# Feed-forward stage: more seven-product steps in the first gate/up pair and in the first-part down projections, with the activation sums scheduled earlier

A Trainium2 kernel in raw Bass, reviewed for correctness before it was run.

## The reference

~~~python
import jax, jax.numpy as jnp
from jax import lax
import numpy as np
D_MODEL = 2048
BATCH = 1
SEQ = 256
DEPTH = 1
N_HEADS = 16
HEAD_DIM = 128
D_ATTN = N_HEADS * HEAD_DIM
MOBA_BLOCK = 256
MOBA_TOPK = 3
Q_CHUNK = 16
ROPE_THETA = 500000.0
ROT_DIM = HEAD_DIM // 4
D_RNN = 2048
N_RNN_BLOCKS = 16
RNN_BLOCK = D_RNN // N_RNN_BLOCKS
CONV_WIDTH = 4
LRU_C = 8.0
MEM_LEN = 256
MEM_HEADS = 4
MEM_HEAD_DIM = 128
D_MEM = MEM_HEADS * MEM_HEAD_DIM
D_FF = -(-8 * D_MODEL // (3 * 256)) * 256
IN_WIDTH = 2 * D_RNN + 3 * D_ATTN + 2 * D_MODEL
RMS_EPS = 1e-6
NEG_INF = -1e30
kernel_name = "hawk_moba_gated_hybrid"
def rmsnorm(x, g):
    xf = x.astype(jnp.float32)
    y = xf * lax.rsqrt(jnp.mean(xf * xf, axis=-1, keepdims=True) + RMS_EPS)
    return (y * g.astype(jnp.float32)).astype(x.dtype)
def partial_rope(x, positions):
    half = ROT_DIM // 2
    inv_freq = jnp.power(ROPE_THETA, -jnp.arange(half, dtype=jnp.float32) / half)
    ang = positions.astype(jnp.float32)[..., None] * inv_freq
    cos = jnp.cos(ang)[:, :, None, :]
    sin = jnp.sin(ang)[:, :, None, :]
    xf = x.astype(jnp.float32)
    x1 = xf[..., :half]
    x2 = xf[..., half:ROT_DIM]
    out = jnp.concatenate([x1 * cos - x2 * sin, x2 * cos + x1 * sin, xf[..., ROT_DIM:]], axis=-1)
    return out.astype(x.dtype)
def causal_depthwise_conv(x, w, b):
    y = lax.conv_general_dilated(
        x, w[:, None, :].astype(x.dtype), window_strides=(1,),
        padding=[(CONV_WIDTH - 1, 0)], dimension_numbers=("NWC", "WIO", "NWC"),
        feature_group_count=x.shape[-1])
    return y + b.astype(x.dtype)
def rg_lru(x, w_a, b_a, w_i, b_i, lam):
    B, S, _ = x.shape
    xb = x.reshape(B, S, N_RNN_BLOCKS, RNN_BLOCK)
    r = jax.nn.sigmoid(jnp.einsum('bsnk,nkj->bsnj', xb, w_a, preferred_element_type=jnp.float32)
                       .reshape(B, S, D_RNN) + b_a.astype(jnp.float32))
    i = jax.nn.sigmoid(jnp.einsum('bsnk,nkj->bsnj', xb, w_i, preferred_element_type=jnp.float32)
                       .reshape(B, S, D_RNN) + b_i.astype(jnp.float32))
    log_a = -LRU_C * r * jax.nn.softplus(-lam.astype(jnp.float32))
    a = jnp.exp(log_a)
    u = jnp.sqrt(-jnp.expm1(2.0 * log_a)) * (i * x.astype(jnp.float32))
    def combine(left, right):
        a1, b1 = left
        a2, b2 = right
        return a1 * a2, a2 * b1 + b2
    _, h = lax.associative_scan(combine, (a, u), axis=1)
    return h.astype(x.dtype)
def moba_attention(q, k, v):
    B, H, S, dh = q.shape
    nb = -(-S // MOBA_BLOCK)
    s_pad = nb * MOBA_BLOCK
    k_sel = min(MOBA_TOPK, nb)
    scale = dh ** -0.5
    pad = ((0, 0), (0, 0), (0, s_pad - S), (0, 0))
    kp = jnp.pad(k, pad)
    vp = jnp.pad(v, pad)
    k_blocks = kp.reshape(B, H, nb, MOBA_BLOCK, dh)
    v_blocks = vp.reshape(B, H, nb, MOBA_BLOCK, dh)
    k_mean = jnp.mean(k_blocks.astype(jnp.float32), axis=3)
    q_blk = jnp.arange(S) // MOBA_BLOCK
    gate = jnp.einsum('bhsd,bhnd->bhsn', q.astype(jnp.float32), k_mean)
    past = jnp.arange(nb)[None, :] < q_blk[:, None]
    gate = jnp.where(past, gate, -jnp.inf)
    _, sel_idx = lax.top_k(gate, k_sel)
    bi = jnp.arange(B)[:, None, None, None]
    hi = jnp.arange(H)[None, :, None, None]
    sel_width = k_sel * MOBA_BLOCK
    def chunk(c):
        start = c * Q_CHUNK
        qc = lax.dynamic_slice_in_dim(q, start, Q_CHUNK, axis=2)
        idx = lax.dynamic_slice_in_dim(sel_idx, start, Q_CHUNK, axis=2)
        pos = start + jnp.arange(Q_CHUNK)
        n_past = pos // MOBA_BLOCK
        valid = jnp.arange(k_sel)[None, :] < n_past[:, None]
        kg = k_blocks[bi, hi, idx]
        vg = v_blocks[bi, hi, idx]
        s_sel = jnp.einsum('bhqd,bhqnkd->bhqnk', qc, kg, preferred_element_type=jnp.float32) * scale
        s_sel = jnp.where(valid[None, None, :, :, None], s_sel, NEG_INF)
        own_start = (start // MOBA_BLOCK) * MOBA_BLOCK
        ko = lax.dynamic_slice_in_dim(kp, own_start, MOBA_BLOCK, axis=2)
        vo = lax.dynamic_slice_in_dim(vp, own_start, MOBA_BLOCK, axis=2)
        s_own = jnp.einsum('bhqd,bhkd->bhqk', qc, ko, preferred_element_type=jnp.float32) * scale
        causal = (own_start + jnp.arange(MOBA_BLOCK))[None, :] <= pos[:, None]
        s_own = jnp.where(causal[None, None], s_own, NEG_INF)
        s_all = jnp.concatenate([s_sel.reshape(B, H, Q_CHUNK, sel_width), s_own], axis=-1)
        p = jax.nn.softmax(s_all, axis=-1)
        p_sel = p[..., :sel_width].reshape(B, H, Q_CHUNK, k_sel, MOBA_BLOCK).astype(v.dtype)
        p_own = p[..., sel_width:].astype(v.dtype)
        o = (jnp.einsum('bhqnk,bhqnkd->bhqd', p_sel, vg, preferred_element_type=jnp.float32)
             + jnp.einsum('bhqk,bhkd->bhqd', p_own, vo, preferred_element_type=jnp.float32))
        return o.astype(q.dtype)
    out = lax.map(chunk, jnp.arange(S // Q_CHUNK))
    return out.transpose(1, 2, 0, 3, 4).reshape(B, H, S, dh)
def hybrid_mixer(h, positions, w_in, conv_w, conv_b, w_a, b_a, w_i, b_i, lam,
                 w_rnn_proj, w_attn_proj, w_mix_out):
    B, S, _ = h.shape
    proj = h @ w_in
    o0 = 0
    xr = proj[..., o0:o0 + D_RNN]; o0 += D_RNN
    yr = proj[..., o0:o0 + D_RNN]; o0 += D_RNN
    q = proj[..., o0:o0 + D_ATTN]; o0 += D_ATTN
    k = proj[..., o0:o0 + D_ATTN]; o0 += D_ATTN
    v = proj[..., o0:o0 + D_ATTN]; o0 += D_ATTN
    g_rnn = proj[..., o0:o0 + D_MODEL]; o0 += D_MODEL
    g_attn = proj[..., o0:o0 + D_MODEL]
    hr = rg_lru(causal_depthwise_conv(xr, conv_w, conv_b), w_a, b_a, w_i, b_i, lam)
    rnn_out = (jax.nn.gelu(yr) * hr) @ w_rnn_proj
    q = partial_rope(q.reshape(B, S, N_HEADS, HEAD_DIM), positions).transpose(0, 2, 1, 3)
    k = partial_rope(k.reshape(B, S, N_HEADS, HEAD_DIM), positions).transpose(0, 2, 1, 3)
    v = v.reshape(B, S, N_HEADS, HEAD_DIM).transpose(0, 2, 1, 3)
    o = moba_attention(q, k, v).transpose(0, 2, 1, 3).reshape(B, S, D_ATTN)
    attn_out = o @ w_attn_proj
    merged = jax.nn.sigmoid(g_rnn) * rnn_out + jax.nn.sigmoid(g_attn) * attn_out
    return merged @ w_mix_out
def memory_cross_attention(h, mem_n, w_q, w_kv, w_o):
    B, S, _ = h.shape
    M = mem_n.shape[1]
    q = (h @ w_q).reshape(B, S, MEM_HEADS, MEM_HEAD_DIM)
    kv = mem_n @ w_kv
    k = kv[..., :D_MEM].reshape(B, M, MEM_HEADS, MEM_HEAD_DIM)
    v = kv[..., D_MEM:].reshape(B, M, MEM_HEADS, MEM_HEAD_DIM)
    s = jnp.einsum('bshd,bmhd->bhsm', q, k, preferred_element_type=jnp.float32) * (MEM_HEAD_DIM ** -0.5)
    p = jax.nn.softmax(s, axis=-1).astype(v.dtype)
    o = jnp.einsum('bhsm,bmhd->bshd', p, v)
    return o.reshape(B, S, D_MEM) @ w_o
def swiglu(h, w_gate, w_up, w_down):
    return (jax.nn.silu(h @ w_gate) * (h @ w_up)) @ w_down
def setup_inputs(seed: int = 0) -> dict:
    key = jax.random.key(seed)
    ks = jax.random.split(key, 32)
    f32 = jnp.float32
    def nrm(k, shape, fan_in):
        return jax.random.normal(k, shape, f32) * (fan_in ** -0.5)
    def gain(k, shape):
        return 1.0 + 0.02 * jax.random.normal(k, shape, f32)
    def bias(k, shape):
        return 0.01 * jax.random.normal(k, shape, f32)
    L = DEPTH
    x = jax.random.normal(ks[0], (BATCH, SEQ, D_MODEL), f32)
    mem = jax.random.normal(ks[1], (BATCH, MEM_LEN, D_MODEL), f32)
    offset = jax.random.randint(ks[2], (BATCH, 1), 0, 1024, dtype=jnp.int32)
    positions = (offset + jnp.arange(SEQ, dtype=jnp.int32)[None, :]).astype(jnp.int32)
    a_init = jax.random.uniform(ks[3], (L, D_RNN), f32, 0.9, 0.999)
    lru_lambda = jnp.log(a_init) - jnp.log1p(-a_init)
    return {
        "x": x,
        "mem": mem,
        "positions": positions,
        "norm_mix_g": gain(ks[4], (L, D_MODEL)),
        "w_in": nrm(ks[5], (L, D_MODEL, IN_WIDTH), D_MODEL),
        "conv_w": nrm(ks[6], (L, CONV_WIDTH, D_RNN), CONV_WIDTH),
        "conv_b": bias(ks[7], (L, D_RNN)),
        "lru_w_a": nrm(ks[8], (L, N_RNN_BLOCKS, RNN_BLOCK, RNN_BLOCK), RNN_BLOCK),
        "lru_b_a": bias(ks[9], (L, D_RNN)),
        "lru_w_i": nrm(ks[10], (L, N_RNN_BLOCKS, RNN_BLOCK, RNN_BLOCK), RNN_BLOCK),
        "lru_b_i": bias(ks[11], (L, D_RNN)),
        "lru_lambda": lru_lambda,
        "w_rnn_proj": nrm(ks[12], (L, D_RNN, D_MODEL), D_RNN),
        "w_attn_proj": nrm(ks[13], (L, D_ATTN, D_MODEL), D_ATTN),
        "w_mix_out": nrm(ks[14], (L, D_MODEL, D_MODEL), D_MODEL),
        "norm_xq_g": gain(ks[15], (L, D_MODEL)),
        "norm_mem_g": gain(ks[16], (L, D_MODEL)),
        "w_xq": nrm(ks[17], (L, D_MODEL, D_MEM), D_MODEL),
        "w_xkv": nrm(ks[18], (L, D_MODEL, 2 * D_MEM), D_MODEL),
        "w_xo": nrm(ks[19], (L, D_MEM, D_MODEL), D_MEM),
        "norm_ffn_g": gain(ks[20], (L, D_MODEL)),
        "w_ffn_gate": nrm(ks[21], (L, D_MODEL, D_FF), D_MODEL),
        "w_ffn_up": nrm(ks[22], (L, D_MODEL, D_FF), D_MODEL),
        "w_ffn_down": nrm(ks[23], (L, D_FF, D_MODEL), D_FF),
        "norm_final_g": gain(ks[24], (D_MODEL,)),
    }
def reference(x, mem, positions, norm_mix_g, w_in, conv_w, conv_b, lru_w_a, lru_b_a,
              lru_w_i, lru_b_i, lru_lambda, w_rnn_proj, w_attn_proj, w_mix_out,
              norm_xq_g, norm_mem_g, w_xq, w_xkv, w_xo, norm_ffn_g, w_ffn_gate,
              w_ffn_up, w_ffn_down, norm_final_g):
    for l in range(DEPTH):
        h = rmsnorm(x, norm_mix_g[l])
        x = x + hybrid_mixer(h, positions, w_in[l], conv_w[l], conv_b[l], lru_w_a[l], lru_b_a[l],
                             lru_w_i[l], lru_b_i[l], lru_lambda[l], w_rnn_proj[l],
                             w_attn_proj[l], w_mix_out[l])
        h = rmsnorm(x, norm_xq_g[l])
        mem_n = rmsnorm(mem, norm_mem_g[l])
        x = x + memory_cross_attention(h, mem_n, w_xq[l], w_xkv[l], w_xo[l])
        h = rmsnorm(x, norm_ffn_g[l])
        x = x + swiglu(h, w_ffn_gate[l], w_ffn_up[l], w_ffn_down[l])
    return rmsnorm(x, norm_final_g)
_drawn_inputs = setup_inputs
def setup_inputs(seed=0):
    import zlib
    import numpy as np
    out = dict(_drawn_inputs(seed))
    spreads = {}
    factors = {'norm_mix_g': 7.397,
     'conv_b': 7.219,
     'lru_b_a': 8.0,
     'lru_b_i': 8.0,
     'norm_xq_g': 8.0,
     'norm_mem_g': 8.0,
     'norm_ffn_g': 16.387,
     'norm_final_g': 8.076}
    for name, (base, spread) in spreads.items():
        noise = np.random.default_rng([zlib.crc32(name.encode()), seed]).standard_normal(out[name].shape)
        drawn = base * np.exp(spread * noise) if base else spread * noise
        out[name] = __import__('jax').numpy.asarray(drawn.astype(out[name].dtype))
    for name, factor in factors.items():
        out[name] = (out[name] * factor).astype(out[name].dtype)
    return out
~~~

## The kernel before

This version passed the check below.

Parts that the change does not touch are left out, as marked.

~~~python
import numpy as np
import concourse.bass as bass
from concourse import mybir
from contextlib import ExitStack
F32 = mybir.dt.float32
F32R = mybir.dt.float32r
I32 = mybir.dt.int32
ALU = mybir.AluOpType
ACT = mybir.ActivationFunctionType
AX = mybir.AxisListType.X
P = 128
SEQ, D, F, MEM = 256, 2048, 5632, 256
TT = SEQ // P
GW = 512
KG = D // GW
NB = GW // P
KT = D // P
R = 4
LEAD = R
CK = 2
CG = KT // CK
WARM_UP = 4
EPS = 1e-6
ATT_SCALE = float(P) ** -0.5
FA, FB = 6, 5
ROT = 16
IN_COLS = {"xr": 0, "yr": D, "q": 2 * D, "k": 3 * D, "v": 4 * D, "g_rnn": 5 * D, "g_attn": 6 * D}
GELU_C = 0.7978845608028654
TWO_PI = 6.283185307179586
MAGIC = 12582912.0
PI_PARTS = [6.25, 0.03125, 0.0019340515136718750]
PI_PARTS.append(TWO_PI - sum(PI_PARTS))
GROUPS = []
for _j in range(KG):
    GROUPS += [("g_rnn", _j, KT), ("xr", _j, KT), ("yr", _j, KT)]
GROUPS += [("k", 0, KT)]
GROUPS += [("rnn_out", _j, KT) for _j in range(KG)]
GROUPS += [("q", 0, KT), ("v", 0, KT), ("g_attn", 0, KT)]
for _j in range(1, KG):
    GROUPS += [("k", _j, KT), ("q", _j, KT), ("v", _j, KT), ("g_attn", _j, KT)]
GROUPS += [("attn_out", _j, KT) for _j in range(KG)]
GROUPS += [("mix", _j, KT) for _j in range(KG)]
GROUPS += [("mem_k", 0, KT), ("mem_q", 0, KT), ("mem_v", 0, KT)]
GROUPS += [("cross_out", _j, NB) for _j in range(KG)]
UP_PLAN = "O0 O1 W3 O2 O4 W5 O6 O7".split()
PLAIN_UP = [f"O{_kp}" for _kp in range(CG)]
DOWN_PLAN = {("a", 0): "O0 O1 O3 O5 W2 O6 O7 W4 O8 O9 O10 O11".split(),
             ("a", 2): "O0 O1 W2 O3 O5 W4 O7 O8 W6 O9 O10 O11".split(),
             ("b", 0): "O0 O1 O3 O5 W2 O6 W4 O7 O8 O9".split()}
X_SUMS = [int(_step[1:]) for _step in UP_PLAN if _step[0] == "W"]
F_SUMS = {_part: sorted({int(_step[1:]) for (_of, _j), _plan in DOWN_PLAN.items() if _of == _part for _step in _plan if _step[0] == "W"})
          for _part in ("a", "b")}
N0, GI, END, KIND, STEPS = {}, {}, {}, {}, {}
_n = _g = 0
for _stage, _j, _tiles in GROUPS:
    N0[_stage, _j], GI[_stage, _j], END[_stage, _j] = _n, _g, _n + _tiles // CK
    _n, _g = _n + _tiles // CK, _g + 1
def steps_of(plan):
    steps = []
    for step in plan:
        kp = int(step[1:])
        steps += [("O", kp, 0), ("O", kp, 1)] if step[0] == "O" else [("A", kp, 0), ("B", kp, 1), ("C", kp, None), ("D", kp, None)]
    return steps
PLACED = []
for _part, _groups in (("a", FA), ("b", FB)):
    for _j in range(_groups):
        PLACED.append((("gate_" + _part, _j), ("up_" + _part, _j), PLAIN_UP if (_part, _j) == ("a", 0) else UP_PLAN))
    for _j in range(0, KG if _part == "a" else KG // 2, 2):
        PLACED.append((("down_" + _part, _j), ("down_" + _part, _j + 1), DOWN_PLAN[_part, _j]))
    if _part == "b":
        PLACED += [(("down_b", _j), None, None) for _j in range(KG // 2, KG)]
for _first, _second, _plan in PLACED:
    if _second is None:
        N0[_first], GI[_first], END[_first] = _n, _g, _n + FB * NB // CK
        _n, _g = _n + FB * NB // CK, _g + 1
        continue
    STEPS[_first] = steps_of(_plan)
    for _c, (_kind, _kp, _half) in enumerate(STEPS[_first]):
        KIND[_n + _c] = _kind
    N0[_first], GI[_first], GI[_second] = _n, _g, _g + 1
    _n, _g = _n + len(STEPS[_first]), _g + 2
    END[_first], END[_second] = _n - 1, _n
CHUNKS = _n
LOADED = [_n for _n in range(CHUNKS) if KIND.get(_n) not in ("C", "D")]
LOAD_OF = {_n: _load for _load, _n in enumerate(LOADED)}
SUMMED = {_kind: sorted(_n for _n in KIND if KIND[_n] == _kind) for _kind in "CD"}
SUM_OF = {_n: _w + 1 for _kind in "CD" for _w, _n in enumerate(SUMMED[_kind])}
FIRST_SUM = {_first: next((_kp for _kind, _kp, _ in _steps if _kind == "A"), None) for _first, _steps in STEPS.items()}
def last_sum(first):
    kinds = [kind for kind, _, _ in STEPS[first]]
    return len(kinds) - 1 - kinds[::-1].index("D") if "D" in kinds else None
LAST_HALVES = [slice(D - GW, D - GW // 2), slice(D - GW // 2, D)]
OUT_PARTS = [slice(0, GW), slice(GW, D - GW), slice(D - GW, D)]
CW, CB, BA, BI, LAM = 0, 4, 5, 6, 7
def build(nc, dram):
    ctx = ExitStack()
    with ctx:
        sems = {}
        def sem(name):
            if name not in sems:
                sems[name] = ctx.enter_context(nc.semaphore(name))
            return sems[name]
        K1 = 1024
        total = 207 * K1
        ctx.enter_context(nc.sbuf_tensor("arena", [P, total], mybir.dt.uint8))
        arena = nc.sbuf_base - total
        top = [0]
        def region(size):
            top[0] += size
            assert top[0] <= total
            return arena + top[0] - size
        def at(name, offset, shape, dt=F32):
            return nc.alloc_sbuf_tensor_at(name, [P] + shape, dt, offset=offset)
        def new(name, shape, dt=F32):
            size = 4 * int(np.prod(shape))
            return at(name, region((size + 31) // 32 * 32), shape, dt)
        raw = new("w_raw", [R, CK, GW])
        whi = new("w_hi", [R, CK, GW], F32R)
        wlo = new("w_lo", [R, CK, GW], F32R)
        xhi = new("x_hi", [KT, SEQ], F32R)
        xlo = new("x_lo", [KT, SEQ], F32R)
        U, V, G, S = region(32 * K1), region(32 * K1), region(16 * K1), region(16 * K1)
# ... lines 123 to 156 left out
        STAGE = [region(4 * K1), region(4 * K1)]
# ... lines 158 to 160 left out
        LW = region(8 * K1)
# ... lines 162 to 165 left out
        PAD = region(4 * NB * (4 + SEQ))
# ... lines 167 to 195 left out
        gps = [ctx.enter_context(nc.psum_tensor(f"group{p}", [P, TT, GW], F32)) for p in range(2)]
        side = [ctx.enter_context(nc.psum_tensor(f"side{p}", [P, NB, SEQ], F32)) for p in range(2)]
# ... lines 198 to 203 left out
        START = 1
# ... lines 205 to 218 left out
        def _(sync):
# ... lines 220 to 269 left out
            for part, f0, groups in (("a", 0, FA), ("b", FA, FB)):
                for j in range(groups):
                    pair(("gate_" + part, j), (dram["w_ffn_gate"], dram["w_ffn_up"]), 0, ((f0 + j) * GW,) * 2)
                for q in range(0, KG if part == "a" else KG // 2, 2):
                    pair(("down_" + part, q), (dram["w_ffn_down"],) * 2, f0 * GW, (q * GW, (q + 1) * GW))
            for q in range(KG // 2, KG):
# ... lines 276 to 282 left out
        def _(pool):
            G_ = nc.gpsimd
# ... lines 285 to 340 left out
        def _(pe):
# ... lines 342 to 362 left out
            def pair_of(first, xh, xl, sh, sl, sums):
# ... lines 364 to 366 left out
                for c, (kind, kp, half) in enumerate(steps):
# ... lines 368 to 373 left out
                    if kind == "O":
                        p = (p0, p1)[half]
                        for k in range(CK):
                            for tt, tok in enumerate((tok0, tok1)):
                                last = products(gps[p][:, tt, :], xh[:, k0 + k, tok], xl[:, k0 + k, tok], s, k,
                                                c < 2 and k == 0, c >= len(steps) - 2 and k == CK - 1)
                    else:
                        w = sums.index(kp)
                        begin, end = kp == order[0], kp == order[-1]
# ... lines 383 to 421 left out
            for j in range(KG):
                if j == 0:
                    first_chunk()
                for c in gemm_of("g_rnn", j, xhi, xlo, first=1 if j == 0 else 0):
                    if j == 0:
                        pe.wait_ge(sem("x_lo"), c + 2)
# ... lines 428 to 453 left out
            for j in range(KG):
                for c in gemm_of("rnn_out", j, vhi, vlo):
                    if j == 0 and c in (0, 6):
                        pe.wait_ge(sem("rnn_lo"), KG - 1 if c == 0 else KG)
            for j in range(KG):
                if j > 0:
# ... lines 460 to 501 left out
            for j in range(KG):
                for c in gemm_of("attn_out", j, vhi, vlo):
                    if j == 0 and c in (0, 6):
                        pe.wait_ge(sem("attn_lo"), KG - 1 if c == 0 else KG)
                    if c == 2 and j >= 1:
                        merge_T(j - 1)
            for j in range(KG):
                for c in gemm_of("mix", j, mhi, mlo):
                    if c == 2:
                        if j == 0:
                            merge_T(KG - 1)
                        else:
                            res_T("x1", GI["mix", j - 1], j - 1)
                    if c == 6 and j == 0:
# ... lines 516 to 522 left out
            pe.wait_ge(sem("x1_lo"), KG)
            for c in gemm_of("mem_q", 0, xhi, xlo):
                if c == 2:
                    wait_taken(pe, GI["mem_k", 0])
                    transpose(ktok, side[0], "ck_T_ps")
            for c in gemm_of("mem_v", 0, vhi, vlo):
                if c == 1:
                    wait_taken(pe, GI["mem_q", 0])
                    transpose(qtok, side[1], "cq_T_ps")
                if c == 2:
                    pe.wait_ge(sem("ck_T"), 1)
                    pe.wait_ge(sem("cq_T"), 1)
                    for tt in range(TT):
                        for b in range(NB):
                            last = nc.tensor.matmul(side[tt][:, b, :], qT[:, b, tt * P:(tt + 1) * P], kT[:, b, :], start=True, stop=True)
                    last.then_inc(sem("cscores"), 1)
                if c == 7:
                    pe.wait_ge(sem("cprob"), TT)
                    for m in range(MEM // P):
                        for b in range(NB):
                            for tt in range(TT):
                                last = nc.tensor.transpose(side[m][:, b, tt * P:(tt + 1) * P], cprob[:, tt, b, m * P:(m + 1) * P], ident)
                    last.then_inc(sem("cprob_T_ps"), 1)
            pe.wait_ge(sem("cprob_T0"), 1)
            pe.wait_ge(sem("cprob_T1"), 1)
            for half in range(2):
                pe.wait_ge(sem("cv0"), half + 1)
                pe.wait_ge(sem("cv1"), half + 1)
                for b in (2 * half, 2 * half + 1):
                    for m in range(MEM // P):
                        last = nc.tensor.matmul(side[half][:, b, :], vtok[:, m, b * P:(b + 1) * P], cprobT[:, m, b, :], start=m == 0, stop=m == 1)
                last.then_inc(sem("cross_o"), 1)
            for j in range(KG):
                for c in gemm_of("cross_out", j, chi, clo, NB):
                    if j == 0:
                        pe.wait_ge(sem("cross_lo"), c + 1)
                    if c == 1 and j >= 1:
                        res_T("x2", GI["cross_out", j - 1], j - 1)
            def inner_T(i):
                pe.wait_ge(sem("inner_tok"), i)
                transpose(stage[0], side[0], "inner_T")
            folds, sums_made, inners = 0, min(1, len(X_SUMS)), 0
            pe.wait_ge(sem("x2_lo"), 2)
            for part, groups in (("a", FA), ("b", FB)):
                for j in range(groups):
                    first = ("gate_" + part, j)
                    for c, kind, kp in pair_of(first, xhi, xlo, xs_hi, xs_lo, X_SUMS):
                        if c == 2 and (part, j) == ("a", 0):
                            res_T("x2", GI["cross_out", KG - 1], KG - 1)
                        if c == 3 and j > 0:
                            inners += 1
                            inner_T(inners)
                        if (part, j, kind) == ("a", 0, "O") and kp in (4, 6):
                            pe.wait_ge(sem("x2_lo"), KG - 1 if kp == 4 else KG)
                        if kind == "A" and kp == FIRST_SUM[first]:
                            pe.wait_ge(sem("sums_lo"), 1)
                            if folds:
                                pe.wait_ge(sem("folded"), folds)
                        if kind == "D" and kp == FIRST_SUM[first] and inners:
                            pe.wait_ge(sem("inner_lo"), inners)
                    if last_sum(first) is not None:
                        folds += 1
                sums_made += len(F_SUMS[part])
                for q in range(0, KG if part == "a" else KG // 2, 2):
                    for c, kind, kp in pair_of(("down_" + part, q), inner_hi, inner_lo, fs_hi, fs_lo, F_SUMS[part]):
                        if c == 3 and q == 0:
                            inners += 1
                            inner_T(inners)
                        if kind == "A" and kp == FIRST_SUM["down_" + part, q]:
                            pe.wait_ge(sem("sums_lo"), sums_made)
                            pe.wait_ge(sem("inner_lo"), inners)
                            if folds:
                                pe.wait_ge(sem("folded"), folds)
                    if last_sum(("down_" + part, q)) is not None:
                        folds += 1
            for c in gemm_of("down_b", KG // 2, inner_hi, inner_lo, FB * NB):
                pass
            n, tiles = N0["down_b", KG - 1], FB * NB
            p, before = buf_of(GI["down_b", KG - 1])
            held = tiles // CK - R
            for c in range(held):
                if c == 0:
                    pe.wait_ge(taken[p], START + before)
                s, used = slot_of(n + c)
                pe.wait_ge(w_ready[s], START + used + 1)
                for k in range(CK):
                    kt = c * CK + k
                    for tt in range(TT):
                        tok = slice(tt * P, (tt + 1) * P)
                        nc.tensor.matmul(gps[p][:, tt, :], inner_hi[:, kt, tok], whi[:, s, k, :], start=kt == 0, stop=False)
                        nc.tensor.matmul(gps[p][:, tt, :], inner_hi[:, kt, tok], wlo[:, s, k, :], start=False, stop=False)
                        last = nc.tensor.matmul(gps[p][:, tt, :], inner_lo[:, kt, tok], whi[:, s, k, :], start=False, stop=False)
                last.then_inc(w_used[s], 1)
            for tt in range(TT):
                tok = slice(tt * P, (tt + 1) * P)
                for c in range(held, tiles // CK):
                    s, used = slot_of(n + c)
                    if tt == 0:
                        pe.wait_ge(w_ready[s], START + used + 1)
                    for k in range(CK):
                        kt = c * CK + k
                        nc.tensor.matmul(gps[p][:, tt, :], inner_hi[:, kt, tok], whi[:, s, k, :], start=False, stop=False)
                        nc.tensor.matmul(gps[p][:, tt, :], inner_hi[:, kt, tok], wlo[:, s, k, :], start=False, stop=False)
                        last = nc.tensor.matmul(gps[p][:, tt, :], inner_lo[:, kt, tok], whi[:, s, k, :], start=False, stop=kt == tiles - 1)
                last.then_inc(sem("last_product"), 1)
        @block.scalar
        def _(act):
            def splits(n, count):
                for c in range(count):
                    yield c
                    m = n + c + LEAD
                    if m < CHUNKS:
                        s, used = slot_of(m)
                        if m in LOAD_OF:
                            r, turn = raw_of(m)
                            src = raw[:, r]
                            act.wait_ge(raw_full[r], 16 * (turn + 1))
                        else:
                            src = w_sums[:, "CD".index(KIND[m])]
                            act.wait_ge(sem("sum_" + KIND[m]), SUM_OF[m])
                        ks = slice(1, 2) if KIND.get(m) == "B" else slice(0, CK)
                        act.wait_ge(w_used[s], START + used)
                        nc.scalar.activation(whi[:, s, ks], src[:, ks], ACT.Copy).then_inc(hi_ready[s], 1)
# ... lines 646 to 722 left out
            for j in range(KG):
                for c in splits(N0["g_rnn", j], CG):
                    if j == 0:
                        if c < R:
                            x_hi(R + c)
                        else:
                            q = slice((c - R) * NB, (c - R + 1) * NB)
                            nc.scalar.activation(x_sq[:, q, :], xT_in[:, q, :], ACT.Square).then_inc(sem("x_squared"), 1)
                        if c == 5:
                            act.dma_start(consts[:, :], dram["consts"]).then_inc(sem("consts_loaded"), 16)
                            act.dma_start(pos_i[:, :], dram["positions"].rearrange("(t p) -> p t", p=P), allow_slow_non_contiguous=True)\
                                .then_inc(sem("consts_loaded"), 16)
                    else:
                        rnn_tail(c, j - 1)
                for c in splits(N0["xr", j], CG):
                    if j == 0 and c == 5:
                        act.wait_ge(sem("x_sums"), 1)
                        nc.scalar.activation(ss["x"][:, :], side[1][:, 0, 0:TT], ACT.Copy, scale=1.0 / D).then_inc(sem("x_mean"), 1)
                    if c == (6 if j == 0 else 0):
                        if j == 0:
                            act.wait_ge(sem("rstd_x"), 1)
# ... lines 744 to 831 left out
            for j in range(KG):
                for c in splits(N0["mix", j], CG):
                    if c == 2:
                        if j == 0:
                            merge_hi(KG - 1)
                            act.dma_start(memT_in[:, :, :], dram["mem_T"]).then_inc(sem("memT_loaded"), 16)
                        else:
                            gained_hi(side[(j - 1) % 2], 1, xhi, j - 1, "x1_T", j, "x1_hi")
                            squares(xres, "x1", j - 1)
# ... lines 841 to 856 left out
                if c == 1:
                    copy(qT[:, :, :], side[1][:, :, :], "cq_T_ps", 1, "cq_T")
                if c in (3, 4):
                    tt = c - 3
                    act.wait_ge(sem("cneg_max"), tt + 1)
                    for b in range(NB):
                        last = nc.scalar.activation(cprob[:, tt, b, :], side[tt][:, b, :], ACT.Exp, scale=ATT_SCALE,
                                                    bias=nmax[:, tt, b:b + 1], accum_out=psum_[:, tt, b:b + 1])
                    last.then_inc(sem("cprob_exp"), 1)
                if c == 7:
                    act.wait_ge(sem("cprob_T_ps"), 1)
                    nc.scalar.activation(cprobT[:, 0], side[0][:, :, :], ACT.Copy).then_inc(sem("cprob_T0"), 1)
                    wait_product(act, END["mem_v", 0])
                    for half in (slice(0, GW // 2), slice(GW // 2, GW)):
                        nc.scalar.activation(vtok[:, 0, half], gps[buf_of(GI["mem_v", 0])[0]][:, 0, half], ACT.Copy, scale=rstd["mem"][:, 0:1])\
                            .then_inc(sem("cv0"), 1)
                    for half in range(2):
                        two = slice(2 * half, 2 * half + 2)
                        act.wait_ge(sem("cross_o"), half + 1)
                        nc.scalar.activation(chi[:, two, :], side[half][:, two, :], ACT.Copy).then_inc(sem("cross_hi"), 1)
            for j in range(KG):
                for c in splits(N0["cross_out", j], 2):
                    if c == 1 and j >= 1:
                        gained_hi(side[(j - 1) % 2], 3, xhi, j - 1, "x2_T", j, "x2_hi")
                        squares(xres, "x2", j - 1)
            made = [0, 0, 0]
            def gate_tanh(first):
                wait_taken(act, GI[first])
                for tt in range(TT):
                    last = nc.scalar.activation(silu[:, tt, :], fold[:, 0, tt, :], ACT.Tanh, scale=hrstd["x2"][:, tt:tt + 1])
                last.then_inc(sem("tanh"), 1)
            def inner_split(kt0, summed):
                made[0] += 1
                act.wait_ge(sem("inner_T"), made[0])
                if summed:
                    nc.scalar.activation(f_in[:, :, :], side[0][:, 0:CK, :], ACT.Copy)
                nc.scalar.activation(inner_hi[:, kt0:kt0 + NB, :], side[0][:, :, :], ACT.Copy).then_inc(sem("inner_hi"), 1)
            def sums_hi(dst, src):
                made[1] += 1
                act.wait_ge(sem("sums"), made[1])
                nc.scalar.activation(dst, src, ACT.Copy).then_inc(sem("sums_hi"), 1)
            def first_fold(first, c):
                if last_sum(first) is not None and c == last_sum(first) + 1:
                    wait_product(act, N0[first] + c)
                    nc.scalar.activation(fold[:, 0, 0, :], P1, ACT.Copy).then_inc(sem("fold_copied"), 1)
            for part, groups in (("a", FA), ("b", FB)):
                for j in range(groups):
                    first = ("gate_" + part, j)
                    summed = 2 * (j - 1) in F_SUMS[part]
                    for c in splits(N0[first], len(STEPS[first])):
                        first_fold(first, c)
                        if (part, j) == ("a", 0):
                            if c == 2:
                                gained_hi(side[1], 3, xhi, KG - 1, "x2_T", KG, "x2_hi")
                                squares(xres, "x2", KG - 1)
                            if c == 7 and X_SUMS:
                                sums_hi(xs_hi[:, :, :, :], x_sum[:, :, :, :])
                        if j > 0:
                            if c == 0:
                                gate_tanh(("gate_" + part, j - 1))
                            if c == 3:
                                inner_split((j - 1) * NB, summed)
                            if c == 5 and summed:
                                sums_hi(fs_hi[:, F_SUMS[part].index(2 * (j - 1))], f_sum[:, :, :])
                for q in range(0, KG if part == "a" else KG // 2, 2):
                    first = ("down_" + part, q)
                    for c in splits(N0[first], len(STEPS[first])):
                        first_fold(first, c)
                        if c == 0 and q == 0:
                            gate_tanh(("gate_" + part, groups - 1))
                        if c == 3 and q == 0:
                            inner_split((groups - 1) * NB, False)
            for q in range(KG // 2, KG):
                for c in splits(N0["down_b", q], FB * 2):
                    if c == 1:
                        wait_taken(act, GI["down_b", q - 1])
                        squares(xres, "x3", 0 if q == KG // 2 else KG - 2)
                    if c == 3 and q == KG // 2:
                        squares(xres, "x3", 1)
            act.wait_ge(sem("squared"), squared[0])
            act.wait_ge(sem("gained"), KG - 1)
            for tt in range(TT):
                for h, cols in enumerate(LAST_HALVES):
                    act.wait_ge(sem("last_added"), tt * 2 + h + 1)
                    nc.scalar.activation(junk[:, tt, cols.start - (D - GW):cols.stop - (D - GW)], xres[:, tt, cols], ACT.Square,
                                         accum_out=ss["x3"][:, tt, KG - 1 + h:KG + h]).then_inc(sem("last_squared"), 1)
                act.wait_ge(sem("rstd_x3"), tt + 1)
                cols = OUT_PARTS[1]
                nc.scalar.activation(xres[:, tt, cols], xres[:, tt, cols], ACT.Copy, scale=rstd["x3"][:, tt:tt + 1]).then_inc(sem("out_middle"), 1)
                act.wait_ge(sem("out_middle"), tt + 1)
                act.dma_start(dram["out"][tt * P:(tt + 1) * P, cols], xres[:, tt, cols]).then_inc(sem("out_stored"), 16)
        @block.vector
        def _(dve):
            V_ = nc.vector
            for signal in (*w_ready, *taken):
                dve.sem_inc(signal, START)
            def splits(n, count):
                for c in range(count):
                    yield c
                    m = n + c + LEAD
                    if m < CHUNKS:
                        s, used = slot_of(m)
                        if KIND.get(m) == "A":
                            weight_sums(m)
                        ks = slice(1, 2) if KIND.get(m) == "B" else slice(0, CK)
                        src = raw[:, raw_of(m)[0]] if m in LOAD_OF else w_sums[:, "CD".index(KIND[m])]
                        dve.wait_ge(hi_ready[s], used + 1)
                        V_.tensor_tensor(wlo[:, s, ks], src[:, ks], whi[:, s, ks].bitcast(F32), ALU.subtract).then_inc(w_ready[s], 1)
            tiles = raw[:, :, :, :].rearrange("p s k n -> p (s k) n")
            def weight_sums(m):
                for half in range(2):
# ... lines 968 to 999 left out
            ORDER = {"x1": 1, "x2": 2, "x3": 3}
# ... lines 1001 to 1202 left out
            for j in range(KG):
                for c in splits(N0["mix", j], CG):
                    if c == 3:
                        if j == 0:
                            merge_lo(KG - 1)
                        else:
                            gained_lo(side[(j - 1) % 2], 1, xhi, xlo, j - 1, "x1")
                    if c == 6:
# ... lines 1211 to 1253 left out
            def sums_of(dst, src):
                A11, A21, A12, A22 = src[..., 0, 0:P], src[..., 0, P:2 * P], src[..., 1, 0:P], src[..., 1, P:2 * P]
                then(V_.tensor_tensor(dst[..., 0, :], A21, A22, ALU.subtract))
                V_.tensor_tensor(dst[..., 2, :], A21, A11, ALU.subtract)
                then(V_.tensor_tensor(dst[..., 1, :], A11, dst[..., 0, :], ALU.subtract))
                V_.tensor_tensor(dst[..., 3, :], A12, dst[..., 1, :], ALU.subtract).then_inc(sem("sums"), 1)
            def sums_lo(dst, src, hi):
                made[2] += 1
                dve.wait_ge(sem("sums_hi"), made[2])
                V_.tensor_tensor(dst, src, hi.bitcast(F32), ALU.subtract).then_inc(sem("sums_lo"), 1)
            def gate_silu():
                made[0] += 1
                dve.wait_ge(sem("tanh"), made[0])
                marks["silu"] = marked(V_.scalar_tensor_tensor(silu[:, :, :], silu[:, :, :], 1.0, fold[:, 0], ALU.add, ALU.mult))
            def inner_tok():
                dve.wait_ge(sem("vector_chain"), marks["silu"])
                for tt in range(TT):
                    last = V_.scalar_tensor_tensor(stage[0][:, tt, :], fold[:, 1, tt, :], silu_scale[:, tt:tt + 1], silu[:, tt, :], ALU.mult, ALU.mult)
                last.then_inc(sem("inner_tok"), 1)
            def inner_rest(kt0):
                made[1] += 1
                dve.wait_ge(sem("inner_hi"), made[1])
                V_.tensor_tensor(inner_lo[:, kt0:kt0 + NB, :], side[0][:, :, :], inner_hi[:, kt0:kt0 + NB, :].bitcast(F32), ALU.subtract)\
                    .then_inc(sem("inner_lo"), 1)
            def fold_rest(first, c):
                at_ = last_sum(first)
                if at_ is not None and c == at_ + 1:
                    made[3] += 1
                    dve.wait_ge(sem("fold_copied"), made[3])
                    wait_product(dve, N0[first] + c)
                    then(V_.tensor_tensor(fold[:, 1, 0, :], fold[:, 0, 0, :], P6, ALU.subtract))
                    then(V_.tensor_tensor(fold[:, 0, 1, :], fold[:, 1, 0, :], P7, ALU.subtract))
                if at_ is not None and c == at_ + 2:
                    V_.tensor_tensor(fold[:, 1, 1, :], Q5, fold[:, 0, 1, :], ALU.subtract)
                    then(V_.tensor_tensor(fold[:, 1, 0, :], Q5, fold[:, 1, 0, :], ALU.subtract))
                    dve.sem_inc(sem("folded"), 1)
            def join(first, half, end):
                p, _ = buf_of(GI[first] + half)
                wait_product(dve, end)
                if last_sum(first) is None:
                    V_.tensor_copy(fold[:, half], gps[p][:, :, :]).then_inc(taken[p], 1)
                else:
                    V_.tensor_tensor(fold[:, half], fold[:, half], gps[p][:, :, :], ALU.add).then_inc(taken[p], 1)
            for part, groups in (("a", FA), ("b", FB)):
                for j in range(groups):
                    first = ("gate_" + part, j)
                    summed = 2 * (j - 1) in F_SUMS[part]
                    count = len(STEPS[first])
                    for c in splits(N0[first], count):
                        fold_rest(first, c)
                        if (part, j) == ("a", 0):
                            if c == 3:
                                gained_lo(side[1], 3, xhi, xlo, KG - 1, "x2")
                                variance("x2")
                                halve("x2")
                            if c == 6 and X_SUMS:
                                picked = [x[:, :, :].rearrange("p (j b) t -> p j b t", b=NB)[:, 1:3, 2:4, :].bitcast(F32) for x in (xhi, xlo)]
                                then(V_.tensor_tensor(both[:, :, :, :], picked[0], picked[1], ALU.add))
                                sums_of(x_sum, both)
                            if c == 9 and X_SUMS:
                                sums_lo(xs_lo[:, :, :, :], x_sum[:, :, :, :], xs_hi[:, :, :, :])
                        if j > 0:
                            if c == 0:
                                gate_silu()
                                inner_tok()
                            if c == 3:
                                inner_rest((j - 1) * NB)
                            if c == 4 and summed:
                                sums_of(f_sum, f_in)
                            if c == 6 and summed:
                                w = F_SUMS[part].index(2 * (j - 1))
                                sums_lo(fs_lo[:, w], f_sum[:, :, :], fs_hi[:, w])
                        if c == count - 2:
                            join(first, 0, END[first])
                        if c == count - 1:
                            join(first, 1, END["up_" + part, j])
                for q in range(0, KG if part == "a" else KG // 2, 2):
                    first = ("down_" + part, q)
                    count = len(STEPS[first])
                    for c in splits(N0[first], count):
                        fold_rest(first, c)
                        if c == 0 and q == 0:
                            gate_silu()
                            inner_tok()
                        if c == 3 and q == 0:
                            inner_rest((groups - 1) * NB)
                        if last_sum(first) is not None and c in (last_sum(first) + 3, last_sum(first) + 4):
                            tt = c - last_sum(first) - 3
                            cols = xres[:, tt, q * GW:(q + 2) * GW].rearrange("p (h n) -> p h n", h=2)
                            then(V_.tensor_tensor(cols, cols, fold[:, :, tt, :], ALU.add))
                        if c >= count - 2:
                            h = c - (count - 2)
                            add_group(GI["down_" + part, q + h], END["down_" + part, q + h], q + h)
            def gained(j):
                dve.wait_ge(sem("gain_final_loaded"), 16)
                dve.wait_ge(sem("squared"), 2 * KG + j + 1)
                cols = slice(j * GW, (j + 1) * GW)
                V_.tensor_tensor(xres[:, :, cols], xres[:, :, cols], gain_final[:, cols].unsqueeze(1).to_broadcast([P, TT, GW]), ALU.mult)\
                    .then_inc(sem("gained"), 1)
            for q in range(KG // 2, KG):
                for c in splits(N0["down_b", q], FB * 2):
                    if c == 4:
                        gained(0 if q == KG // 2 else KG - 2)
                    if c == 6 and q == KG // 2:
                        gained(1)
                    if c == 6 and q == KG - 1:
                        then(V_.tensor_reduce(base[:, :], ss["x3"][:, :, 0:KG - 1], AX, ALU.add))
                        then(V_.tensor_scalar(base[:, :], base[:, :], 1.0 / D, EPS, ALU.mult, ALU.add))
                    if c == FB * 2 - 1 and q == KG // 2:
                        add_group(GI["down_b", q], END["down_b", q], q)
            last_group = slice((KG - 1) * GW, D)
            p, _ = buf_of(GI["down_b", KG - 1])
            for tt in range(TT):
                dve.wait_ge(sem("last_product"), tt + 1)
                for cols in LAST_HALVES:
# ... lines 1369 to 1380 left out
NAMES = ["x", "mem", "positions", "norm_mix_g", "w_in", "conv_w", "conv_b", "lru_w_a", "lru_b_a", "lru_w_i", "lru_b_i",
         "lru_lambda", "w_rnn_proj", "w_attn_proj", "w_mix_out", "norm_xq_g", "norm_mem_g", "w_xq", "w_xkv", "w_xo",
         "norm_ffn_g", "w_ffn_gate", "w_ffn_up", "w_ffn_down", "norm_final_g"]
PARAMS = ["conv_b", "lru_b_a", "lru_b_i", "lru_lambda", "norm_mix_g", "norm_xq_g", "norm_mem_g", "norm_ffn_g"]
# ... lines 1385 to 1390 left out
def kernel(**inputs):
# ... lines 1392 to 1408 left out
    for name, a in arrays.items():
        tensors[name[3:]] = nc.dram_tensor(name, a.shape, mybir.dt.from_np(a.dtype), kind="ExternalInput").ap()
    tensors["out"] = nc.dram_tensor("out", (SEQ, D), F32, kind="ExternalOutput").ap()
# ... lines 1412 to 1415 left out
~~~

## The change

The kernel saves TensorE work by replacing some pairs of plain chunks ("O" steps) with a four-chunk "W" step that forms a 2x2 block product from seven products and summed operands. The change gives the first gate/up pair one such step through `FIRST_UP_PLAN`, and raises the part-a down pairs from two and three such steps to three and four. The sums of the activations are therefore made at the very start of that first pair, at chunks 0, 1 and 2. TensorE also waits for all of `x2_lo` before the first summed product, because the summed products reuse the `side` PSUM banks.

~~~diff
--- before.py
+++ after.py
@@ -42,11 +42,11 @@
 GROUPS += [("mix", _j, KT) for _j in range(KG)]
 GROUPS += [("mem_k", 0, KT), ("mem_q", 0, KT), ("mem_v", 0, KT)]
 GROUPS += [("cross_out", _j, NB) for _j in range(KG)]
 UP_PLAN = "O0 O1 W3 O2 O4 W5 O6 O7".split()
-PLAIN_UP = [f"O{_kp}" for _kp in range(CG)]
-DOWN_PLAN = {("a", 0): "O0 O1 O3 O5 W2 O6 O7 W4 O8 O9 O10 O11".split(),
-             ("a", 2): "O0 O1 W2 O3 O5 W4 O7 O8 W6 O9 O10 O11".split(),
+FIRST_UP_PLAN = "O0 O1 O2 O4 W3 O5 O6 O7".split()
+DOWN_PLAN = {("a", 0): "O0 O1 O3 W2 O5 O7 W4 O8 W6 O9 O10 O11".split(),
+             ("a", 2): "O0 O1 W2 O3 O5 W4 O7 W6 O9 W8 O10 O11".split(),
              ("b", 0): "O0 O1 O3 O5 W2 O6 W4 O7 O8 O9".split()}
 X_SUMS = [int(_step[1:]) for _step in UP_PLAN if _step[0] == "W"]
 F_SUMS = {_part: sorted({int(_step[1:]) for (_of, _j), _plan in DOWN_PLAN.items() if _of == _part for _step in _plan if _step[0] == "W"})
           for _part in ("a", "b")}
@@ -63,9 +63,9 @@
     return steps
 PLACED = []
 for _part, _groups in (("a", FA), ("b", FB)):
     for _j in range(_groups):
-        PLACED.append((("gate_" + _part, _j), ("up_" + _part, _j), PLAIN_UP if (_part, _j) == ("a", 0) else UP_PLAN))
+        PLACED.append((("gate_" + _part, _j), ("up_" + _part, _j), FIRST_UP_PLAN if (_part, _j) == ("a", 0) else UP_PLAN))
     for _j in range(0, KG if _part == "a" else KG // 2, 2):
         PLACED.append((("down_" + _part, _j), ("down_" + _part, _j + 1), DOWN_PLAN[_part, _j]))
     if _part == "b":
         PLACED += [(("down_b", _j), None, None) for _j in range(KG // 2, KG)]
@@ -574,8 +574,9 @@
                             inner_T(inners)
                         if (part, j, kind) == ("a", 0, "O") and kp in (4, 6):
                             pe.wait_ge(sem("x2_lo"), KG - 1 if kp == 4 else KG)
                         if kind == "A" and kp == FIRST_SUM[first]:
+                            pe.wait_ge(sem("x2_lo"), KG)
                             pe.wait_ge(sem("sums_lo"), 1)
                             if folds:
                                 pe.wait_ge(sem("folded"), folds)
                         if kind == "D" and kp == FIRST_SUM[first] and inners:
@@ -908,9 +909,9 @@
                         if (part, j) == ("a", 0):
                             if c == 2:
                                 gained_hi(side[1], 3, xhi, KG - 1, "x2_T", KG, "x2_hi")
                                 squares(xres, "x2", KG - 1)
-                            if c == 7 and X_SUMS:
+                            if c == 1:
                                 sums_hi(xs_hi[:, :, :, :], x_sum[:, :, :, :])
                         if j > 0:
                             if c == 0:
                                 gate_tanh(("gate_" + part, j - 1))
@@ -1305,13 +1306,13 @@
                             if c == 3:
                                 gained_lo(side[1], 3, xhi, xlo, KG - 1, "x2")
                                 variance("x2")
                                 halve("x2")
-                            if c == 6 and X_SUMS:
+                            if c == 0:
                                 picked = [x[:, :, :].rearrange("p (j b) t -> p j b t", b=NB)[:, 1:3, 2:4, :].bitcast(F32) for x in (xhi, xlo)]
                                 then(V_.tensor_tensor(both[:, :, :, :], picked[0], picked[1], ALU.add))
                                 sums_of(x_sum, both)
-                            if c == 9 and X_SUMS:
+                            if c == 2:
                                 sums_lo(xs_lo[:, :, :, :], x_sum[:, :, :, :], xs_hi[:, :, :, :])
                         if j > 0:
                             if c == 0:
                                 gate_silu()
~~~

## The check

The check is the build for the chip, then a run in the instruction-level simulator with its race detector on. The run must end, and the outputs must be finite and agree with the reference within bounds. The ways it can end:

A. it passes
B. a data race: two accesses to the same memory (SBUF, PSUM or DRAM) that nothing orders, a PSUM bank conflict among them
C. a semaphore race: a wait that different increments can meet, or an increment or clear that is not ordered with a wait and can change what the wait sees
D. deadlock or hang: instructions wait on each other for ever, whether the build finds the cycle, the simulator stops, or the run times out
E. NaN or inf turns up in an output or on the way
F. wrong values: finite, but they differ from the reference by more than the check allows
G. a read of memory that was never written or still holds another tile's data, or an access out of bounds
H. the build refuses the kernel: no space, an operand or instruction that the hardware rules do not allow, or a check of the builder such as low-precision accumulation
I. the chip stops the program with an error

## The review, before the run

**Plan coverage and step counts: safe.** `FIRST_UP_PLAN` names kp 0..7 once and both part-a down plans name 0..11 once. All begin and end with O, so the `c < 2` and `c >= len(steps) - 2` start/stop flags hold. The first pair has 18 steps with W3 at 8..11. Down (a,0) has 30 steps with its last D at 23. Down (a,2) has 32 steps with its last D at 27. Each O or W makes two loads, so A keeps an even raw slot. The pattern W, O, W already ran in part b.

**Sum counts: safe.** `F_SUMS["a"]` becomes [2,4,6,8]. These are made at gate j = 2..5, and FA = 6 reaches j = 5. `sums_made` is 1+4 = 5, then 7, matching the increments. `fs_hi`/`fs_lo` need a fourth entry. Their allocation is not shown, so a small H risk remains.

**Side banks before W3: safe.** The last `res_T` writes `side[1]`, and `gained_lo(KG - 1)` reads it at c == 3. The new `pe.wait_ge(sem("x2_lo"), KG)` covers both `side` tensors. With a single W, `begin` and `end` are both true, which is harmless if they drive start and stop separately.

**Deadlock: none found.** DVE c=0 makes `sums`, ACT c=1 makes `sums_hi`, DVE c=2 makes `sums_lo`, and PE needs them at chunk 8. PE's transpose at c=2 feeds ACT c=2 and DVE c=3. Chunk 8 is split at c=4, after all of these.

**Folds in gate/up: safe.** In the first pair they run at 12 and 13, and the joins at 16 and 17.

**Same-engine dependencies on VectorE: doubtful.** The kernel never relies on program order for a VectorE read after a VectorE write. In the printed code it uses `then(...)`, a mark on `vector_chain`, or a round trip through another engine. Two places lose that ordering.

1. The activation sums at c == 0 read `picked`, which is kt 6,7 and 10,11 of `xhi` and `xlo`. `xlo` kt 10,11 come from VectorE's own `gained_lo` for group 2, late in `cross_out`. At the old place (c == 6), `gained_lo(KG - 1)` and `variance` stood between. The former waits for `x2_hi`, which depends through PE on the last `cross_out` add. At c == 0 the visible waits are on `hi_ready` and on the last `cross_out` products. Neither depends on the third `x2_lo` increment, and no `wait_ge(sem("x2_lo"), 3)` was added on VectorE. Only hidden lines could close this.

2. Down (a,2) now has only two O steps after its last W. The fold additions run at `last_sum(first) + 3` and `+ 4`, which are c = 30 and 31. `add_group` runs at `c >= count - 2`, also c = 30 and 31.
   - At c = 30, `add_group` for the first half updates `xres[:, :, q*GW:(q+1)*GW]` for both token tiles.
   - At c = 31, `V_.tensor_tensor(cols, cols, fold[:, :, tt, :], ALU.add)` with tt = 1 reads and rewrites `xres[:, 1, q*GW:(q+2)*GW]`, which includes those columns.
   - Between them stands only the weight split, with `dve.wait_ge(hi_ready[s], used + 1)`. That comes from ACT, which waited on PE's use of chunk 30 and not on this add.
   - Every earlier plan left three O steps, so both fold additions, each under `then`, preceded any `add_group`: 26 and 27 against 28 and 29.

   The `then` orders a fold addition before a later `add_group`, never the reverse. Unless the hidden body of `add_group` waits for itself, nothing orders these two accesses. The Trainium skill's VectorE page says that the drain between instructions does not make a same-engine read-after-write safe.

**Numerics: low risk.** There are a few more block sums, still with hi/lo splits. The order of the additions into `xres` does not change the value materially.

Least trust: the chunk 30 and 31 additions into `xres` in down (a,2), then the early read of `xlo`.

A 22%, B 65%, C 1%, D 2%, E 1%, F 3%, G 2%, H 3%, I 1%.

Forecast: B

## The result

The version failed with a data race.

~~~text
RaceCondition: Single-core race (core 0)
READ(x_lo_53) without proper synchronization with prior op WRITE(x_lo_53) which is DVE instruction #682, but this READ is only synchronized with DVE instructions through #677.
Prior Instruction I-14241 : DVE TensorScalarPtr out=[dt.float32r@x_lo_53_set+2560:[[4096, 128], [1, 256]]] in=[dt.float32@side0_set+512:[[1024, 128], [1, 256]], dt.float32@params_109_set+186:[[192, 128], [1, 1]], dt.float32@x_hi_52_set+2560:[[4096, 128], [1, 256]]] op0=AluOpType.mult reverse0=False op1=AluOpType.subtract reverse1=False apply_transpose=False is_tensor_scalar_addr=False is_scalar_tensor_tensor=True is_tensor_tensor_scan=False negate_second_output=False 
Current Instruction I-14247 : DVE TensorTensor out=[dt.float32@x2_both_88_set:[[1024, 128], [1, 1024]]] in=[dt.float32@x_hi_52_set+1536:[[4096, 128], [1024, 2], [1, 512]], dt.float32@x_lo_53_set+1536:[[4096, 128], [1024, 2], [1, 512]]] op=AluOpType.add  update:S[vector_chain]++1
~~~

## The repair

A later version passed the same check. Against the failing version:

~~~diff
--- before.py
+++ after.py
@@ -39,19 +39,19 @@
 for _j in range(1, KG):
     GROUPS += [("k", _j, KT), ("q", _j, KT), ("v", _j, KT), ("g_attn", _j, KT)]
 GROUPS += [("attn_out", _j, KT) for _j in range(KG)]
 GROUPS += [("mix", _j, KT) for _j in range(KG)]
 GROUPS += [("mem_k", 0, KT), ("mem_q", 0, KT), ("mem_v", 0, KT)]
 GROUPS += [("cross_out", _j, NB) for _j in range(KG)]
 UP_PLAN = "O0 O1 W3 O2 O4 W5 O6 O7".split()
 FIRST_UP_PLAN = "O0 O1 O2 O4 W3 O5 O6 O7".split()
 DOWN_PLAN = {("a", 0): "O0 O1 O3 W2 O5 O7 W4 O8 W6 O9 O10 O11".split(),
-             ("a", 2): "O0 O1 W2 O3 O5 W4 O7 W6 O9 W8 O10 O11".split(),
+             ("a", 2): "O0 W2 O1 O3 W4 O5 W6 O7 W8 O9 O10 O11".split(),
              ("b", 0): "O0 O1 O3 O5 W2 O6 W4 O7 O8 O9".split()}
 X_SUMS = [int(_step[1:]) for _step in UP_PLAN if _step[0] == "W"]
 F_SUMS = {_part: sorted({int(_step[1:]) for (_of, _j), _plan in DOWN_PLAN.items() if _of == _part for _step in _plan if _step[0] == "W"})
           for _part in ("a", "b")}
 N0, GI, END, KIND, STEPS = {}, {}, {}, {}, {}
 _n = _g = 0
 for _stage, _j, _tiles in GROUPS:
     N0[_stage, _j], GI[_stage, _j], END[_stage, _j] = _n, _g, _n + _tiles // CK
     _n, _g = _n + _tiles // CK, _g + 1
@@ -1302,18 +1302,19 @@
                     count = len(STEPS[first])
                     for c in splits(N0[first], count):
                         fold_rest(first, c)
                         if (part, j) == ("a", 0):
                             if c == 3:
                                 gained_lo(side[1], 3, xhi, xlo, KG - 1, "x2")
                                 variance("x2")
                                 halve("x2")
                             if c == 0:
+                                dve.wait_ge(sem("x2_lo"), KG - 1)
                                 picked = [x[:, :, :].rearrange("p (j b) t -> p j b t", b=NB)[:, 1:3, 2:4, :].bitcast(F32) for x in (xhi, xlo)]
                                 then(V_.tensor_tensor(both[:, :, :, :], picked[0], picked[1], ALU.add))
                                 sums_of(x_sum, both)
                             if c == 2:
                                 sums_lo(xs_lo[:, :, :, :], x_sum[:, :, :, :], xs_hi[:, :, :, :])
                         if j > 0:
                             if c == 0:
                                 gate_silu()
                                 inner_tok()
~~~

## Which parts matter

Each of these was run through the same check:

- only the part of the repair at lines 48 to 48 (from `("a", 2): "O0 O1 W2 O3 O5 W4 O7 W6 O9 W8 O10 O11".split(),`) of the failing version: failed with a data race, as before
- only the part of the repair at lines 1311 to 1311 (from `picked = [x[:, :, :].rearrange("p (j b) t -> p j b t", b=NB)[:, 1:3, 2`) of the failing version: failed with a data race ("RaceCondition: Single-core race (core 0) / READ(x_res_82) without proper synchronization with prior op WRITE(x_res_82) which is DVE instruction #1025, but this READ is only synchronized with DVE instructions through #1024. / Prior Instruction I-14995 : DVE TensorTensor wait:S[w_used2]>=134 out=[dt.float32@x_res_82_set+1024:[[4096, 128], [2048, 2], [1, 512]]] in=[dt.float32@x_res_82_set+1024:[[4096, 128], [2048, 2], [1, 512]], dt.float32@group1_set:[[1024, 128], [1, 1024]]] op=AluOpType.add  update:S[taken1]++1")

## Why

The change puts two independent, unordered accesses on VectorE. Each is a read of bytes that an earlier VectorE instruction wrote, with no wait between that orders the two.

**First race, in `x_lo`.** The sums now start at `c == 0` of the pair `("gate_a", 0)`. `picked` selects groups 1 and 2, tiles 2 and 3 of each, which are kt 6, 7, 10 and 11. With 256 elements per kt, the tool's read at `x_lo_53_set+1536` with `[1024, 2], [1, 512]` covers exactly these.

The prior write, at `+2560`, is kt 10. It reads `side0_set+512` and subtracts `x_hi`, so it belongs to `gained_lo` for group 2. It is DVE instruction #682, and the read is ordered only through #677.

Before the change the sums stood at `c == 6`, after `gained_lo(side[1], 3, xhi, xlo, KG - 1, "x2")` and `variance("x2")` at `c == 3`. That version passed. Some wait in those bodies probably ordered group 2, but they are left out, so which one is not settled. The new `pe.wait_ge(sem("x2_lo"), KG)` stands on TensorE and does not order VectorE's read.

**Second race, in `x_res`.** The new plan for `("a", 2)` has 32 steps:

- W8 takes steps 24 to 27, so `last_sum` is 27.
- The fold additions fall on `last_sum(first) + 3` and `+ 4`, which are c = 30 and 31.
- `add_group` runs at `c >= count - 2`, which is also c = 30 and 31.

At c = 30, `add_group` for the first half rewrites column group 2 of both token tiles. At c = 31, the fold addition for `tt = 1` reads token tile 1 of column groups 2 and 3. The run with only the wait added names that writer. It is a `TensorTensor` on `x_res_82_set+1024` (column 2 × 512) that reads `group1` and ends in `S[taken1]++1`. The message as printed does not show the reader. In the printed code the `tt = 1` fold addition is the one that fits.

**What the repair does.**

- `dve.wait_ge(sem("x2_lo"), KG - 1)` makes VectorE wait for three group increments, so group 2 is complete before `picked` is read. The calls of `gained_lo` that should make those increments are earlier VectorE work, though its body is not printed, and the passing run shows no deadlock. It removes the first race.
- The new plan `"O0 W2 O1 O3 W4 O5 W6 O7 W8 O9 O10 O11"` also has 32 steps, but W8 ends at 25. The fold additions move to 28 and 29, before `add_group` at 30 and 31, and each sits under `then`. It removes the second race.

The runs show that both are needed. The plan alone fails as before, and the wait alone exposes the `x_res` race. Both are cures rather than ways to silence the checker, because each sets a real order.

`FIRST_UP_PLAN`, the plan for `("a", 0)`, TensorE's added wait, and the earlier `sums_hi` and `sums_lo` are unchanged in the passing version.

The repair also moves W2 ahead of O1, W4 ahead of O5 and W6 ahead of O7. The runs do not show whether that matters; moving only O9 behind W8 is not run.

## On a chip

The order is missing on a chip too: the Trainium skill's VectorE page says a same-engine read-after-write without a semaphore can read stale data. The same page found that one intervening VectorE instruction removed the staleness, and the split's subtract into `wlo` stands between the two `x_res` accesses. Visible damage is therefore possible but not shown, for `x_res` or for `x_lo`.

## The review in hindsight

The review chose the right letter and named both races, each later met by a run, the second as far as the writer that the message prints. The deciding step for the first was to ask which VectorE wait covers kt 10 and 11: "Neither depends on the third `x2_lo` increment, and no `wait_ge(sem("x2_lo"), 3)` was added on VectorE". That is the wait the repair adds. For the second it was the count that put the fold additions and `add_group` both on c = 30 and 31.

Both items under "Least trust" were real. The check stops at the second, the read of `xlo`, which runs much earlier.

There is one small flaw. It wrote "Every earlier plan left three O steps" and gave 26 and 27 against 28 and 29 for all of them. Those numbers are the old `("a", 2)` only. The old `("a", 0)` left four O steps, with 22 and 23 against 26 and 27, and `("b", 0)` had 20 and 21 against 22 and 23. The conclusion holds, because each old plan left at least three.

## What to carry to other kernels

When a computation moves earlier in a schedule, list the waits that used to stand before it on its own engine and check that each operand is still covered. A wait added on another engine does not by itself order this one. When a step plan changes, recompute every offset counted from its last special step against those counted from its end, and look for the first set meeting the second. On VectorE, treat a read of bytes that an earlier VectorE instruction wrote as needing a semaphore.
